# A change to a kernel

A Trainium2 kernel in raw Bass. Each change is traced through the code before it is run; then its result is given, and at the end why.

## The inputs

From the reference program:

~~~python
D_MODEL = 2048
BATCH = 1
SEQ = 256
DEPTH = 2
N_MIXERS = 2
N_ATT_LAYERS = (DEPTH + 1) // 2
N_REC_LAYERS = DEPTH // 2
NORM_EPS = 1e-6
MASK_VALUE = -1e30
LB_FLOOR = 1e-30
DILATED_GROUPS = ((128, 1), (512, 4), (2048, 16))
N_GROUPS = len(DILATED_GROUPS)
ATT_HEAD_DIM = 128
ATT_HEADS_PER_GROUP = D_MODEL // 256
ATT_BLOCK = 128
ROPE_THETA = 500000.0
ROPE_DIM = ATT_HEAD_DIM // 4
ATT_IN_WIDTH = N_GROUPS * 3 * ATT_HEADS_PER_GROUP * ATT_HEAD_DIM
ATT_OUT_WIDTH = ATT_HEADS_PER_GROUP * ATT_HEAD_DIM
HGRN_EXPAND = 128
HGRN_HEADS = D_MODEL // HGRN_EXPAND
HGRN_DK = HGRN_EXPAND
HGRN_DV = D_MODEL // HGRN_HEADS
HGRN_CHUNK = 16
HGRN_IN_WIDTH = 4 * D_MODEL
D_FF = 4 * D_MODEL
kernel_name = "hybrid_dilated_attn_hgrn2_trunk"
_drawn_inputs = setup_inputs
def setup_inputs(seed: int = 0) -> dict:
    key = jax.random.key(seed)
    ks = jax.random.split(key, 12)
    f32 = jnp.float32
    x = jax.random.normal(ks[0], (BATCH, SEQ, D_MODEL), f32)
    offsets = jax.random.randint(ks[1], (BATCH, 1), 0, 4096, dtype=jnp.int32)
    positions = offsets + jnp.arange(SEQ, dtype=jnp.int32)[None, :]
    norm_gains = 1.0 + 0.02 * jax.random.normal(ks[2], (DEPTH, 4, D_MODEL), f32)
    w_att_in = jax.random.normal(ks[3], (N_ATT_LAYERS, D_MODEL, ATT_IN_WIDTH), f32) * D_MODEL ** -0.5
    w_att_out = jax.random.normal(ks[4], (N_ATT_LAYERS, ATT_OUT_WIDTH, D_MODEL), f32) * ATT_OUT_WIDTH ** -0.5
    w_rec_in = jax.random.normal(ks[5], (N_REC_LAYERS, D_MODEL, HGRN_IN_WIDTH), f32) * D_MODEL ** -0.5
    rec_lower_bounds = 0.5 * jax.random.normal(ks[6], (N_REC_LAYERS, HGRN_HEADS * HGRN_DK), f32)
    rec_out_norm = 1.0 + 0.02 * jax.random.normal(ks[7], (N_REC_LAYERS, HGRN_DV), f32)
    w_rec_out = jax.random.normal(ks[8], (N_REC_LAYERS, HGRN_HEADS * HGRN_DV, D_MODEL), f32) * D_MODEL ** -0.5
    w_ff1 = jax.random.normal(ks[9], (DEPTH, D_MODEL, D_FF), f32) * D_MODEL ** -0.5
    w_ff2 = jax.random.normal(ks[10], (DEPTH, D_FF, D_MODEL), f32) * D_FF ** -0.5
    return {"x": x, "positions": positions, "norm_gains": norm_gains,
            "w_att_in": w_att_in, "w_att_out": w_att_out,
            "w_rec_in": w_rec_in, "rec_lower_bounds": rec_lower_bounds,
            "rec_out_norm": rec_out_norm, "w_rec_out": w_rec_out,
            "w_ff1": w_ff1, "w_ff2": w_ff2}
def setup_inputs(seed=0):
    import zlib
    import numpy as np
    out = dict(_drawn_inputs(seed))
    spreads = {}
    factors = {}
    for name, (base, spread) in spreads.items():
        noise = np.random.default_rng([zlib.crc32(name.encode()), seed]).standard_normal(out[name].shape)
        drawn = base * np.exp(spread * noise) if base else spread * noise
        out[name] = jnp.asarray(drawn.astype(out[name].dtype))
    for name, factor in factors.items():
        out[name] = (out[name] * factor).astype(out[name].dtype)
    return out
~~~

## The kernel

This version passes the check below. Parts that the changes do not touch are left out, as marked.

~~~python
from contextlib import ExitStack
import numpy as np
import concourse.bass as bass
from concourse import mybir
F32 = mybir.dt.float32
F32R = mybir.dt.float32r
I32 = mybir.dt.int32
U32 = mybir.dt.uint32
ALU = mybir.AluOpType
ACT = mybir.ActivationFunctionType
AX = mybir.AxisListType
P = 128
TOK = 256
HALVES = TOK // P
D = 2048
KC = D // P
# ... lines 17 to 23 stand in the diff
ATT_HEADS = 8
GROUPS = 3
DILATION = (1, 4, 16)
WINDOW = (128, 512, 2048)
ATT_W = 3 * P
ATT_BLOCK_TILES = KC // KK
ATT_TILES = GROUPS * ATT_BLOCK_TILES
HALF_ROPE = 16
ROPE_THETA = 500000.0
MASKED = -1e30
REC_HEADS = 16
REC_TILES = KC // KK
# ... lines 36 to 40 left out
FF_TILES = 8
EPS = 1e-6
AT_ATT = 0
AT_ATT_OUT = AT_ATT + ATT_HEADS * ATT_TILES
AT_FF0 = AT_ATT_OUT + ATT_HEADS // 4 * COLS * 2
AT_REC = AT_FF0 + FF_BLOCKS * 2 * FF_TILES
AT_REC_OUT = AT_REC + REC_HEADS * REC_TILES
AT_FF1 = AT_REC_OUT + REC_HEADS // 4 * COLS * 2
TILES = AT_FF1 + FF_BLOCKS * 2 * FF_TILES
class Steps:
    def __init__(self, eng, sem, base=0):
        self.eng, self.sem, self.base, self.count = eng, sem, base, 0
    def note(self, ins):
        ins.then_inc(self.sem, 1)
# ... lines 55 to 63 left out
def hybrid_trunk(nc, x, positions, norm_gains, pre_gains, lower_bound, rec_gain, s_att_in, s_att_out,
                 s_rec_in, s_rec_out, s_up, s_down, out):
    with ExitStack() as ctx:
# ... lines 67 to 75 left out
        u_hi = sb("u_hi", [P, KC, TOK], F32R)
        u_lo = sb("u_lo", [P, KC, TOK], F32R)
# ... lines 78 to 82 left out
        gain_pre = sb("gain_pre", [P, 4, KC])
        ident = sb("ident", [P, P])
# ... lines 85 to 140 left out
        pairB = psum("pairB", [P, HALVES, NB])
        pairS = psum("pairS", [P, HALVES, NB])
        bankX = psum("bankX", [P, NB])
        bankO = psum("bankO", [P, NB])
        turn_bank = [bankX[:], bankO[:], pairS[:, 0], pairS[:, 1]]
        def out_pair(b, n):
            if b == 0:
                return pairA if n % 2 else pairB
# ... lines 149 to 155 stand in the diff
        pos_in, bound_in, rgain_in = sem("pos_in"), sem("bound_in"), sem("rgain_in")
        pre_in, post_in = sem("pre_in"), sem("post_in")
# ... lines 158 to 172 left out
        NORM = [norm_sems(b) for b in range(5)]
# ... lines 174 to 198 left out
        y_add = [sem(f"y_add{b}") for b in range(4)]
# ... lines 200 to 207 left out
        def _(sp):
            def load(stream, width, index, base, i, per, t):
                slot = (base + t) % RAW
                at = index if isinstance(index, int) else sp.snap(index)
                if base + t >= RAW or not isinstance(i, int) or i:
                    sp.wait_ge(lo_made, i * per + (base + t - RAW + 1))
                src = stream[at] if isinstance(at, int) else stream[bass.ds(at, 1)].squeeze(0)
                sp.dma_start(raw[:, slot, 0:width], src).then_inc(landed[slot], 16)
            def mlp_loads(layer, base):
                for t in range(FF_TILES):
                    load(s_up, KK * NB, layer * P + t, base, 0, 0, t)
                with sp.Fori(0, FF_BLOCKS - 1) as i:
# ... lines 220 to 223 left out
                        load(s_down, KK * NB, i * FF_TILES + (layer * P + t),
                             base + 2 * FF_TILES, i, 2 * FF_TILES, t)
# ... lines 226 to 237 stand in the diff
            sp.dma_start(bounds[:, 0, :], lower_bound).then_inc(bound_in, 16)
            sp.dma_start(rgain[:], rec_gain).then_inc(rgain_in, 16)
            for t in range(RAW, ATT_TILES):
                load(s_att_in, KK * ATT_W, t, AT_ATT, 0, 0, t)
            with sp.Fori(1, ATT_HEADS) as hd:
                for t in range(ATT_TILES):
                    load(s_att_in, KK * ATT_W, hd * ATT_TILES + t, AT_ATT, hd, ATT_TILES, t)
            for t in range(AT_FF0 - AT_ATT_OUT):
                load(s_att_out, KK * NB, t, AT_ATT_OUT, 0, 0, t)
# ... lines 247 to 256 left out
            for c in range(COLS):
                for m in range(HALVES):
                    sp.wait_ge(NORM[4]["h_new"], HALVES * c + m + 1)
                    sp.dma_start(out_rows[:, m, c * NB:(c + 1) * NB],
                                 h[:, m, c * NB:(c + 1) * NB]).then_inc(out_sent, 16)
            sp.wait_ge(out_sent, 16 * COLS * HALVES)
        @block.gpsimd
        def _(pool):
# ... lines 265 to 289 left out
            for layer in range(2):
                pool.wait_ge(NORM[1 + 2 * layer]["h_new"], COLS * HALVES)
                for m in range(HALVES):
                    nc.gpsimd.memset(y[:, m, :], 0.0).then_inc(y_add[1 + 2 * layer], 1)
        @block.tensor
        def _(pe):
# ... lines 296 to 301 left out
            def tile(pair, s_hi, s_lo, chunk0, at, i, per, width, first, last, half_sem=None, free=None,
# ... lines 303 to 305 left out
                for m in range(HALVES):
                    if first and free is not None:
                        free(m)
                    if ready is not None:
                        ready(m)
                    for kk in range(KK):
                        k = chunk0 + kk
                        mm = three_pass(pair[:, m, 0:width], s_hi[:, k, m * P:(m + 1) * P],
                                        s_lo[:, k, m * P:(m + 1) * P], slot, kk, width,
                                        first and kk == 0, last and kk == KK - 1)
# ... lines 316 to 344 stand in the diff
                if g == 2:
                    pe.wait_ge(a_qk, hp * 3 + 1)
                bank = bankO if g == 1 else bankX
                for j in range(4):
                    src = az[:, j % 2, 3 * g + j // 2, :]
                    t = pe.transpose(bank[:, j * P:(j + 1) * P], src, ident[:])
# ... lines 351 to 387 left out
            def att_project(hd, prev):
                for t in range(ATT_TILES):
                    g, tb = divmod(t, ATT_BLOCK_TILES)
                    first_block = isinstance(hd, int) and hd == 0 and g == 0
                    tile(pairB if g == 1 else pairA, u_hi, u_lo, tb * KK, AT_ATT + t, hd, ATT_TILES, ATT_W,
                         tb == 0, tb == ATT_BLOCK_TILES - 1, a_half, att_block_free(hd, g),
                         (lambda m: wait_u(0, tb, m)) if first_block else None)
# ... lines 395 to 416 left out
            def out_tile(t, base, b, evac_sem, half_sem):
                kq, c, pr = t // 8, t // 2 % 4, t % 2
                n = t // 2
                def free(m):
                    if b == 0 and n < 2:
                        pe.wait_ge(evac_sem, 6 * ATT_HEADS - 3 + 2 * n + m)
                    elif b == 0:
                        pe.wait_ge(y_add[b], n - 1)
# ... lines 425 to 428 left out
                    elif n != 1:
                        pe.wait_ge(y_add[b], {2: 1, 3: 3, 5: 4}.get(n, n - 1))
                tile(out_pair(b, n), c_hi, c_lo, kq * 4 + pr * KK, base + t, 0, 0, NB, pr == 0, pr == 1,
                     half_sem, free)
# ... lines 433 to 439 stand in the diff
            hp = ATT_HEADS - 1
            for t in range(16):
# ... lines 442 to 465 left out
            def up(layer, base, i, t, first_block):
# ... lines 467 to 469 left out
                tile(pairA, u_hi, u_lo, t * KK, base + t, 0 if isinstance(i, int) else i, 2 * FF_TILES, NB,
                     t == 0, t == FF_TILES - 1, f_half[layer], free,
                     (lambda m: wait_u(1 + 2 * layer, t, m)) if first_block else None)
                if first_block:
                    turn_next(1 + 2 * layer, t)
            def turn_hidden(layer, i):
                for m in range(HALVES):
                    pe.wait_ge(f_hid[layer], i * 2 + (1 + m))
                    bank = bankO if m else bankX
# ... lines 479 to 481 left out
            def down(layer, base, i, t):
# ... lines 483 to 485 left out
                def free(m):
                    pe.wait_ge(y_add[1 + 2 * layer], i * 4 + (c + 1))
                last = isinstance(i, int) and i == FF_BLOCKS - 1
                tile(pairS if c % 2 else pairB, hid_hi, hid_lo, 4 * last + pr * KK, base + t,
                     0 if isinstance(i, int) else i, 2 * FF_TILES, NB, pr == 0, pr == 1,
# ... lines 491 to 497 stand in the diff
                    for t in range(FF_TILES):
# ... lines 499 to 524 left out
            def rec_scores(hp):
                pe.wait_ge(r_levels, hp + 1)
                for m in range(HALVES):
                    half, right = m * P, m * P // 2
# ... lines 529 to 555 left out
            def rec_mix(t, front, back):
                if t == 0 and front is not None:
                    rec_turn(front)
                if t == 0 and back is not None:
                    rec_pv(back)
                if t == 3 and back is not None:
                    rec_turn_out(back, last=front is None)
# ... lines 563 to 569 stand in the diff
                turn_next(2, t)
            def rec_project(hd, front, back):
                for t in range(REC_TILES):
                    tile(pairA, u_hi, u_lo, t * KK, AT_REC + t, hd, REC_TILES, NB, t == 0, t == REC_TILES - 1,
# ... lines 574 to 578 left out
            for t in range(32):
# ... lines 580 to 584 left out
                if t == 5:
                    pe.wait_ge(y_add[2], 2)
# ... lines 587 to 592 left out
        def _(act):
            def high(at, i, per, width=KK * NB):
                if isinstance(i, int) and i * per + at >= TILES:
                    return
                slot, rounds = at % RAW, per // RAW
                act.wait_ge(landed[slot], i * (16 * rounds) + 16 * (at // RAW + 1))
                if at >= SPLIT or not isinstance(i, int):
                    act.wait_ge(tiles_used, i * per + (at - SPLIT + 1))
                nc.scalar.activation(w_hi[:, at % SPLIT, 0:width], raw[:, slot, 0:width],
                                     ACT.Copy).then_inc(hi_made, 1)
            def square_y(b, c, count):
                n = NORM[b]
                if c == 0:
                    nc.scalar.activation(stat[:, 44 + b:45 + b], eps_col, ACT.Sqrt)
                act.wait_ge(y_add[b - 1], count)
                for m in range(HALVES):
                    if c == COLS - 1 and m:
                        act.wait_ge(y_add[b - 1], count + 1)
                    if c or m:
# ... lines 612 to 631 stand in the diff
                n = NORM[b]
                for m in range(HALVES):
                    q = c * HALVES + m
                    if b:
                        act.wait_ge(n["h_new"], q + 1)
# ... lines 637 to 640 left out
                    elif b:
                        act.wait_ge(n["ssq_y_made"], COLS * HALVES)
# ... lines 643 to 650 stand in the diff
                if t in (0, 1, 3, 5):
                    square_h(b, (t + 1) // 2)
                if t == 6:
                    act.wait_ge(NORM[b]["mean_h_made"], 1)
                    nc.scalar.activation(rstd_u, mean_h, ACT.Sqrt).then_inc(NORM[b]["root_h_made"], 1)
                    if b:
                        act.wait_ge(NORM[b]["gained"], COLS * HALVES)
                    act.dma_start(gain_post[:], post.partition_broadcast(P)).then_inc(post_in, 16)
            def att_evacuate(hd, g):
                pair = pairB if g == 1 else pairA
                for m in range(HALVES):
                    if m == 0:
                        act.wait_ge(a_half, hd * 3 + (g + 1))
                    else:
                        act.wait_ge(tiles_used, hd * ATT_TILES + (AT_ATT + (g + 1) * ATT_BLOCK_TILES))
                    nc.scalar.activation(az[:, m, 3 * g:3 * g + 3, :],
                                         pair[:, m, 0:ATT_W].rearrange("p (s n) -> p s n", s=3), ACT.Copy,
                                         scale=rstd_u[:, m:m + 1]).then_inc(a_evac, 1)
            def att_copy_v(hp):
                act.wait_ge(a_evac, hp * 6 + 6)
                for m in range(HALVES):
                    ins = nc.scalar.activation(a_v[:, m, :, :], az[:, m, 2:9:3, :], ACT.Copy)
                ins.then_inc(a_vcopied, 1)
            def att_copy_qk(hp, g):
                act.wait_ge(a_turned, hp * 3 + (g + 1))
                bank = bankO if g == 1 else bankX
                nc.scalar.activation(a_qkT[:, g, :], bank[:], ACT.Copy).then_inc(a_qk, 1)
# ... lines 678 to 682 left out
            def att_copy_pt(hp, m):
# ... lines 684 to 686 left out
                nc.scalar.activation(a_pT[:, 0:n], flat[:, 0:n], ACT.Copy).then_inc(a_pt, 1)
            def att_output(hp, m):
                act.wait_ge(a_pv, hp * 2 + (2 - m))
                act.wait_ge(a_rs, hp * 2 + (2 - m))
                nc.scalar.activation(a_o[:, m, :], bankO[:, m * P:(m + 1) * P], ACT.Copy,
                                     scale=a_rsum[:, m:m + 1]).then_inc(a_out, 1)
            def att_high(hp):
                act.wait_ge(a_oturned, hp + 1)
                dst = c_hi[:, hp, :] if isinstance(hp, int) else c_hi[:, bass.ds(hp, 1), :].squeeze(1)
                nc.scalar.activation(dst, bankX[:, 0:TOK], ACT.Copy).then_inc(a_ohi, 1)
            def att_head(hd, prev, last=False):
                for t in range(ATT_TILES):
# ... lines 699 to 720 left out
                    first_block = prev is None and t < ATT_BLOCK_TILES
                    if first_block:
                        first_before(0, t)
                    if prev is None and t == 13:
# ... lines 725 to 727 left out
                    if prev is None and t == 14:
                        act.wait_ge(bexp_in, 1)
                        nc.scalar.activation(bounds[:, 1, :], bounds[:, 1, :], ACT.Exp).then_inc(bexp_out, 1)
# ... lines 731 to 737 stand in the diff
                        high(AT_ATT + t + SPLIT, hd, ATT_TILES, KK * (NB if into_next else ATT_W))
# ... lines 739 to 746 stand in the diff
            att_head(ATT_HEADS - 1, ATT_HEADS - 2, last=True)
            hp = ATT_HEADS - 1
            for t in range(16):
# ... lines 750 to 764 left out
                    att_copy_pt(hp, 0)
                if t == 7:
# ... lines 767 to 772 stand in the diff
                    square_y(1, (t - 9) // 2, 5 + (t - 9) // 2)
            square_y(1, COLS - 1, 8)
            def hidden(layer, i, used):
                for m in range(HALVES):
                    if m == 0:
                        act.wait_ge(f_half[layer], i + 1)
                    else:
                        act.wait_ge(tiles_used, used)
                    nc.scalar.activation(m_h[:, m, :], pairA[:, m, :], ACT.Relu,
                                         scale=rstd_u[:, m:m + 1]).then_inc(f_relu[layer], 1)
# ... lines 783 to 785 left out
            def hidden_high(layer, i):
                for m in range(HALVES):
                    act.wait_ge(f_turned[layer], i * 2 + (1 + m))
                    bank = bankO if m else bankX
                    at = 4 * (isinstance(i, int) and i == FF_BLOCKS - 1)
                    nc.scalar.activation(hid_hi[:, at:at + 4, m * P:(m + 1) * P],
                                         bank[:].rearrange("p (k t) -> p k t", k=4),
                                         ACT.Copy).then_inc(f_hi[layer], 1)
# ... lines 794 to 800 stand in the diff
                    if t == FF_TILES - 1:
                        hidden(layer, 0, base + FF_TILES)
                    high(base + t + SPLIT, 0, 0)
                    first_after(b, t, norm_gains[layer, 3])
# ... lines 805 to 828 left out
            def rec_evacuate(hd):
                for m in range(HALVES):
# ... lines 831 to 834 left out
                    else:
                        act.wait_ge(tiles_used, hd * REC_TILES + (AT_REC + REC_TILES))
                    nc.scalar.activation(rz[:, m, :], pairA[:, m, :], ACT.Copy,
                                         scale=rstd_u[:, m:m + 1]).then_inc(r_evac, 1)
            def rec_sigmoids(hp):
# ... lines 840 to 842 left out
                nc.scalar.activation(r_q, bankX[:, 0:TOK], ACT.Copy).then_inc(r_qcopied, 1)
            def rec_values(hp):
# ... lines 845 to 847 left out
                nc.scalar.activation(r_v, rz[:, :, 2 * P:3 * P], ACT.Copy).then_inc(r_vcopied, 1)
                nc.scalar.activation(r_sgate, rz[:, :, 3 * P:4 * P], ACT.Sigmoid).then_inc(r_sgated, 1)
            def rec_across(hp):
                act.wait_ge(r_scored, hp + 1)
                nc.scalar.activation(r_A[:, TOK:3 * P], pairB[:, 0, TOK:3 * P], ACT.Copy).then_inc(r_across, 1)
# ... lines 853 to 859 left out
            def rec_high(hp):
                act.wait_ge(r_oturned, hp + 1)
                dst = c_hi[:, hp, :] if isinstance(hp, int) else c_hi[:, bass.ds(hp, 1), :].squeeze(1)
                nc.scalar.activation(dst, bankX[:, 0:TOK], ACT.Copy, scale=rgain[:, 0:1]).then_inc(r_ohi, 1)
# ... lines 864 to 874 left out
            def rec_head(hd, front, back):
                for t in range(REC_TILES):
                    first_block = isinstance(hd, int) and hd == 0
                    if first_block:
# ... lines 879 to 882 left out
                    high(AT_REC + t + SPLIT, hd, REC_TILES)
# ... lines 884 to 890 stand in the diff
            rec_head(1, 0, None)
            with act.Fori(2, REC_HEADS) as hd:
                rec_head(hd, hd - 1, hd - 2)
            for t in range(32):
                if t < 8:
# ... lines 896 to 901 stand in the diff
                    square_y(3, (t - 25) // 2, 13 + (t - 25) // 2)
            square_y(3, COLS - 1, 16)
# ... lines 904 to 906 left out
        def _(dve):
            V = nc.vector
            def low(at, i, per, width=KK * NB):
                if isinstance(i, int) and i * per + at >= TILES:
                    return
                dve.wait_ge(hi_made, i * per + (at + 1))
                V.tensor_tensor(w_lo[:, at % SPLIT, 0:width], raw[:, at % RAW, 0:width],
                                w_hi[:, at % SPLIT, 0:width].bitcast(F32), ALU.subtract).then_inc(lo_made, 1)
            def gain_y(b, c, halves=range(HALVES)):
# ... lines 916 to 919 left out
                for m in halves:
                    dve.wait_ge(n["ssq_y_made"], HALVES * c + m + 1)
                    V.tensor_tensor(y[:, m, cols], y[:, m, cols], gain_post[:, cols],
                                    ALU.mult).then_inc(n["gained"], 1)
            def root_y(b):
                n = NORM[b]
                s = Steps(dve, n["steps"])
                gain_y(b, COLS - 1, [0])
                dve.wait_ge(n["ssq_y_made"], COLS * HALVES)
                s.link(V.tensor_reduce(mean_y, ssq_y, AX.X, ALU.add))
# ... lines 930 to 962 stand in the diff
                    s.link(V.tensor_reduce(mean_h, ssq_h, AX.X, ALU.add))
                    V.tensor_scalar(mean_h, mean_h, 1.0 / D, EPS, ALU.mult, ALU.add).then_inc(n["mean_h_made"], 1)
# ... lines 965 to 978 stand in the diff
                dve.wait_ge(masks_ready, 1)
                dve.wait_ge(ident_ready, 1)
                onehot = carve(4608, 32)
                for g in range(GROUPS):
# ... lines 983 to 985 left out
                    s.link(V.tensor_reduce(onehot[:, 0:d], ident[:].rearrange("p (b r) -> p r b", r=d),
# ... lines 987 to 995 left out
            def setup_angles(s):
                half = HALF_ROPE
# ... lines 998 to 1039 left out
            def att_rotate(hp, s):
# ... lines 1041 to 1043 left out
                for m in range(HALVES):
# ... lines 1045 to 1054 left out
                    ins = V.tensor_tensor(qk(az[:, m, :, 16:32]), qk(cosx[:, :, 1, :]), qk(sinx[:, :, 0, :]),
# ... lines 1056 to 1060 left out
            def att_mask(hp, m, s):
# ... lines 1062 to 1069 left out
                V.tensor_scalar(a_max[:, m:m + 1], a_max[:, m:m + 1], -1.0, None,
                                ALU.mult).then_inc(a_maxed, 1)
# ... lines 1072 to 1074 left out
            def att_low(hp):
# ... lines 1076 to 1080 left out
                V.tensor_tensor(lo, bankX[:, 0:TOK], hi.bitcast(F32), ALU.subtract).then_inc(a_olo, 1)
            ATT_STEPS = 11
            def att_head(hd, prev, last=False):
                s = Steps(dve, a_steps, None if prev is None else prev * ATT_STEPS)
                setup = Steps(dve, v_setup)
                for t in range(ATT_TILES):
# ... lines 1087 to 1091 left out
                    if prev is not None:
# ... lines 1093 to 1100 left out
                        if t == 12:
                            att_rsum(prev, 0)
# ... lines 1103 to 1117 stand in the diff
                if half is not None:
                    dve.wait_ge(*half)
                    V.tensor_tensor(dst[:, 0, :], dst[:, 0, :], pair[:, 0, :], ALU.add).then_inc(y_add[b], 1)
                    between()
                    dve.wait_ge(tiles_used, used)
# ... lines 1123 to 1140 stand in the diff
            att_head(ATT_HEADS - 1, ATT_HEADS - 2, last=True)
            hp = ATT_HEADS - 1
# ... lines 1143 to 1166 left out
            def hidden_low(layer, i):
                for m in range(HALVES):
                    dve.wait_ge(f_hi[layer], i * 2 + (1 + m))
                    bank = bankO if m else bankX
                    at = 4 * (isinstance(i, int) and i == FF_BLOCKS - 1)
                    V.tensor_tensor(hid_lo[:, at:at + 4, m * P:(m + 1) * P],
                                    bank[:].rearrange("p (k t) -> p k t", k=4),
                                    hid_hi[:, at:at + 4, m * P:(m + 1) * P].bitcast(F32),
                                    ALU.subtract).then_inc(f_lo[layer], 1)
            def mlp(layer, base):
                b = 1 + 2 * layer
                root_y(b)
                first_blocks(b, base + SPLIT - 2)
# ... lines 1180 to 1186 stand in the diff
                            hidden_low(layer, i)
# ... lines 1188 to 1194 stand in the diff
                for t in range(2 * FF_TILES):
                    if t == 1:
                        hidden_low(layer, last - 1)
                    if t == FF_TILES + 4:
# ... lines 1199 to 1211 stand in the diff
                        low(at + t + SPLIT, 0, 0)
                    if t == 3:
# ... lines 1214 to 1228 left out
            def rec_level(hp, s, j, root_op):
# ... lines 1230 to 1234 left out
                def halves(v):
# ... lines 1236 to 1265 left out
            def rec_assemble(hp, s):
# ... lines 1267 to 1274 left out
                for j in range(MASK_LEVELS):
                    w = 1 << j
                    dst = rows.rearrange("p (m b two w) -> p m b two w", m=HALVES, two=2, w=w)[:, :, :, 1, :]
                    ins = V.tensor_tensor(dst, dst, r_prod[:, :, j * 64:(j + 1) * 64].rearrange(
# ... lines 1279 to 1304 left out
            def rec_output(hp, s):
                s.last()
                dve.wait_ge(r_gate, hp + 1)
                for m in range(HALVES):
                    ins = V.scalar_tensor_tensor(out=r_o[:, m, :], in0=bankO[:, m * P:(m + 1) * P],
                                                 scalar=r_rs[:, m:m + 1], in1=r_G[:, m, :],
                                                 op0=ALU.mult, op1=ALU.mult)
                ins.then_inc(r_out, 1)
            def rec_low(hp):
# ... lines 1314 to 1318 left out
                V.scalar_tensor_tensor(out=lo, in0=bankX[:, 0:TOK], scalar=rgain[:, 0:1], in1=hi.bitcast(F32),
                                       op0=ALU.mult, op1=ALU.subtract).then_inc(r_olo, 1)
# ... lines 1321 to 1338 left out
            def rec_head(hd, front, back):
                sf = Steps(dve, r_front_steps, None if front is None else front * REC_FRONT_STEPS)
                sb_ = Steps(dve, r_back_steps, None if back is None else back * REC_BACK_STEPS)
                for t in range(REC_TILES):
                    if isinstance(hd, int) and hd == 0:
                        first_before(2, t)
                    if isinstance(hd, int) and hd == 0 and t == 7:
                        V.memset(pairB[:, 0, :], 0.0).then_inc(zmem, 1)
                        dve.wait_ge(zmem, 1)
                        V.memset(r_A, 0.0).then_inc(r_olo, 1)
                    rec_mix(t, front, back, sf, sb_)
# ... lines 1350 to 1357 stand in the diff
            first_blocks(2, AT_REC + SPLIT - 2)
            dve.wait_ge(rgain_in, 16)
# ... lines 1360 to 1426 left out
~~~

## The check

Each version is built for the chip and then run in the instruction-level simulator with its race detector on. The run must end, and the outputs must be finite and agree with the reference within bounds. A version can fail by a data race, a semaphore race, a deadlock, NaN or inf, wrong values, a read of memory that it has not written, or a refusal by the build. The simulator fills memory that was never written with NaN and refuses most reads of bytes that still belong to an earlier tile. The race detector takes semaphore waits and drains, with what follows from them, as order. Queue order serves between TensorE's matmuls and transposes, except in the row-tile case below; on another engine it does not order a compute instruction's write after an earlier compute instruction's read, whatever the distance. It also counts as data races, when nothing orders them, two engines on one PSUM bank and 32-partition quadrant, reads included; two matmuls from different row tiles of one tiling mode into one bank and quadrant; and two Pool instructions in which different Q7 cores both read or both write the same 16 partitions, the cores being counted from each operand's start partition. A wait on an engine's compute instruction covers its earlier compute instructions. Most reads of SBUF or PSUM bytes last written under another tensor's name are refused, padding included.

## Change 1, to the kernel above

~~~diff
--- before.py
+++ after.py
@@ -17,7 +17,7 @@
 NB = 512
 KK = 2
 RAW = 8
-START_WARM = 16
+START_WARM = 10
 WARM = 20
 SPLIT = 4
 COLS = D // NB
@@ -149,7 +149,7 @@
             if n < 4:
                 return pairS if n == 1 else pairA
             return pairA if n % 2 else pairB
-        FIRST_SPLITS = [[2], [3], [4, 5], [6, 7]]
+        FIRST_SPLITS = [[3], [4, 5]]
         landed = [sem(f"landed{s}") for s in range(RAW)]
         hi_made, lo_made, tiles_used = sem("hi_made"), sem("lo_made"), sem("tiles_used")
         x_in = [sem(f"x_in{c}") for c in range(COLS)]
@@ -226,12 +226,11 @@
                 for t in range(FF_TILES):
                     load(s_down, KK * NB, layer * P + (FF_BLOCKS - 1) * FF_TILES + t,
                          base + (2 * FF_BLOCKS - 1) * FF_TILES, 0, 0, t)
+            sp.dma_start(gain_pre[:], pre_gains).then_inc(pre_in, 16)
             for c in range(COLS):
                 cols = slice(c * NB, (c + 1) * NB)
                 sp.dma_start(h[:, :, cols],
                              x.rearrange("(m p) d -> p m d", p=P)[:, :, cols]).then_inc(x_in[c], 16)
-                if c == 0:
-                    sp.dma_start(gain_pre[:], pre_gains).then_inc(pre_in, 16)
                 for t in ([0], [1, 2], [3, 4], [5, 6, 7])[c]:
                     load(s_att_in, KK * ATT_W, t, AT_ATT, 0, 0, t)
             sp.dma_start(pos_i[:], positions).then_inc(pos_in, 16)
@@ -316,29 +315,31 @@
                     if m == 0 and last and half_sem is not None:
                         mm.then_inc(half_sem, 1)
                 mm.then_inc(tiles_used, 1)
-            def turn_block(b, c):
+            def turn_chunks(b, t):
                 n = NORM[b]
-                for m in range(HALVES):
-                    q = c * HALVES + m
+                c = t // 2
+                for m in range(HALVES):
+                    u = HALVES * t + m
                     if b:
-                        pe.wait_ge(n["h_new"], q + 1)
+                        pe.wait_ge(n["h_new"], HALVES * c + m + 1)
                     else:
                         pe.wait_ge(x_in[c], 16)
-                    if q >= 4:
-                        pe.wait_ge(n["u_lo_made"], q - 3)
-                    for j in range(4):
-                        t = pe.transpose(turn_bank[q % 4][:, j * P:(j + 1) * P],
-                                         h[:, m, c * NB + j * P:c * NB + (j + 1) * P], ident[:])
-                    t.then_inc(n["turned"], 1)
+                    if u >= 4:
+                        pe.wait_ge(n["u_lo_made"], u - 3)
+                    for j in range(KK):
+                        k = KK * t + j
+                        ins = pe.transpose(turn_bank[u % 4][:, j * P:(j + 1) * P],
+                                           h[:, m, k * P:(k + 1) * P], ident[:])
+                    ins.then_inc(n["turned"], 1)
             def keep_warm(count):
                 for _ in range(count):
                     pe.matmul(bankX[:], u_hi[:, 0, 0:P], u_hi[:, 0:2, :].rearrange("p k t -> p (k t)"),
                               start=True, stop=True)
             def wait_u(b, t, m):
-                pe.wait_ge(NORM[b]["u_lo_made"], HALVES * (t * KK // 4) + m + 1)
+                pe.wait_ge(NORM[b]["u_lo_made"], HALVES * t + m + 1)
             def turn_next(b, t):
-                if t % 2 == 0 and t // 2 + 1 < COLS:
-                    turn_block(b, t // 2 + 1)
+                if t + 2 < KC // KK:
+                    turn_chunks(b, t + 2)
             def att_turn(hp, g):
                 if g == 0:
                     pe.wait_ge(a_rot, hp + 1)
@@ -433,7 +434,8 @@
             pe.wait_ge(ident_ready, 1)
             for _ in range(START_WARM):
                 pe.transpose(bankX[:, 0:P], ident[:], ident[:])
-            turn_block(0, 0)
+            for t in range(2):
+                turn_chunks(0, t)
             att_project(0, None)
             with pe.Fori(1, ATT_HEADS) as hd:
                 att_project(hd, hd - 1)
@@ -491,7 +493,8 @@
                      f_half[layer] if last and t == FF_TILES - 1 else None, free)
             def mlp(layer, base):
                 keep_warm(WARM)
-                turn_block(1 + 2 * layer, 0)
+                for t in range(2):
+                    turn_chunks(1 + 2 * layer, t)
                 for t in range(FF_TILES):
                     up(layer, base, 0, t, True)
                 with pe.Fori(0, FF_BLOCKS - 2) as i:
@@ -563,7 +566,8 @@
                 if t == 5 and front is not None:
                     rec_scores(front)
             keep_warm(WARM)
-            turn_block(2, 0)
+            for t in range(2):
+                turn_chunks(2, t)
             for t in range(REC_TILES):
                 tile(pairA, u_hi, u_lo, t * KK, AT_REC + t, 0, 0, NB, t == 0, t == REC_TILES - 1, r_half, None,
                      lambda m: wait_u(2, t, m))
@@ -612,20 +616,26 @@
                         act.wait_ge(n["ssq_y_made"], c * HALVES + m)
                     nc.scalar.activation(junk[:], y[:, m, c * NB:(c + 1) * NB], ACT.Square,
                                          accum_out=ssq_y[:, m, c:c + 1]).then_inc(n["ssq_y_made"], 1)
+            def out_first(b, base, t):
+                n = t // 2
+                if t % 2 and n < 4:
+                    act.wait_ge(tiles_used, base + t + 1)
+                    nc.scalar.activation(y[:, :, n * NB:(n + 1) * NB], out_pair(b, n)[:],
+                                         ACT.Copy).then_inc(y_add[b], 1)
             def root_y(b):
                 act.wait_ge(NORM[b]["mean_y_made"], 1)
                 nc.scalar.activation(rstd_y, mean_y, ACT.Sqrt).then_inc(NORM[b]["root_y_made"], 1)
-            def high_u(b, c):
+            def high_u(b, t):
                 n = NORM[b]
-                if c == 0 and b == 0:
+                if b == 0 and t == 0:
                     act.wait_ge(pre_in, 16)
                 for m in range(HALVES):
-                    q = c * HALVES + m
-                    act.wait_ge(n["turned"], q + 1)
-                    for j in range(4):
-                        k = 4 * c + j
+                    u = HALVES * t + m
+                    act.wait_ge(n["turned"], u + 1)
+                    for j in range(KK):
+                        k = KK * t + j
                         ins = nc.scalar.activation(u_hi[:, k, m * P:(m + 1) * P],
-                                                   turn_bank[q % 4][:, j * P:(j + 1) * P], ACT.Copy,
+                                                   turn_bank[u % 4][:, j * P:(j + 1) * P], ACT.Copy,
                                                    scale=gain_pre[:, b, k:k + 1])
                     ins.then_inc(n["u_hi_made"], 1)
             def square_h(b, c):
@@ -643,8 +653,8 @@
                     nc.scalar.activation(junk[:], h[:, m, c * NB:(c + 1) * NB], ACT.Square,
                                          accum_out=ssq_h[:, m, c:c + 1]).then_inc(n["ssq_h_made"], 1)
             def first_before(b, t):
-                if t % 2 == 0 and t // 2 + 1 < COLS:
-                    high_u(b, t // 2 + 1)
+                if t + 2 < KC // KK:
+                    high_u(b, t + 2)
                 if t == 7:
                     act.wait_ge(NORM[b]["rstd_u_made"], 1)
             def first_after(b, t, post):
@@ -731,7 +741,7 @@
                     if t % ATT_BLOCK_TILES == ATT_BLOCK_TILES - 1:
                         att_evacuate(hd, t // ATT_BLOCK_TILES)
                     into_next = last and t + SPLIT >= ATT_TILES
-                    if first_block and t < SPLIT:
+                    if first_block and t < 2:
                         for at in FIRST_SPLITS[t]:
                             high(at, 0, 0, KK * ATT_W)
                     else:
@@ -739,8 +749,10 @@
                     if first_block:
                         first_after(0, t, norm_gains[0, 1])
             high(0, 0, 0, KK * ATT_W)
-            high_u(0, 0)
+            for t in range(2):
+                high_u(0, t)
             high(1, 0, 0, KK * ATT_W)
+            high(2, 0, 0, KK * ATT_W)
             att_head(0, None)
             with act.Fori(1, ATT_HEADS - 1) as hd:
                 att_head(hd, hd - 1)
@@ -767,6 +779,7 @@
                     att_output(hp, 0)
                 if t == 8:
                     att_high(hp)
+                out_first(0, AT_ATT_OUT, t)
                 if t < 15:
                     high(AT_ATT_OUT + t + SPLIT, 0, 0)
                 if t in (9, 11, 13):
@@ -794,7 +807,8 @@
             def mlp(layer, base):
                 b = 1 + 2 * layer
                 root_y(b)
-                high_u(b, 0)
+                for t in range(2):
+                    high_u(b, t)
                 high(base + SPLIT - 1, 0, 0)
                 for t in range(FF_TILES):
                     first_before(b, t)
@@ -884,7 +898,8 @@
                     if first_block:
                         first_after(2, t, norm_gains[1, 1])
             root_y(2)
-            high_u(2, 0)
+            for t in range(2):
+                high_u(2, t)
             high(AT_REC + SPLIT - 1, 0, 0)
             act.wait_ge(rgain_in, 16)
             rec_head(0, None, None)
@@ -896,6 +911,7 @@
                     rec_mix(t, REC_HEADS - 1, REC_HEADS - 2)
                 elif t < 16:
                     rec_mix(t - 8, None, REC_HEADS - 1)
+                out_first(2, AT_REC_OUT, t)
                 if t < 31:
                     high(AT_REC_OUT + t + SPLIT, 0, 0)
                 if t in (25, 27, 29):
@@ -930,33 +946,35 @@
                 V.tensor_scalar(mean_y, mean_y, 1.0 / D, EPS, ALU.mult, ALU.add).then_inc(n["mean_y_made"], 1)
                 dve.wait_ge(n["root_y_made"], 1)
                 s.link(V.reciprocal(rstd_y, rstd_y))
-            def renew(b, c):
+            def renew(b, c, halves=range(HALVES)):
                 n = NORM[b]
                 cols = slice(c * NB, (c + 1) * NB)
-                for m in range(HALVES):
+                for m in halves:
                     dve.wait_ge(n["gained"], HALVES * c + m + 1)
                     V.scalar_tensor_tensor(out=h[:, m, cols], in0=y[:, m, cols],
                                            scalar=rstd_y[:, m:m + 1], in1=h[:, m, cols],
                                            op0=ALU.mult, op1=ALU.add).then_inc(n["h_new"], 1)
-            def low_u(b, c):
+            def low_u(b, t):
                 n = NORM[b]
-                if c == 0 and b == 0:
+                if b == 0 and t == 0:
                     dve.wait_ge(pre_in, 16)
                 for m in range(HALVES):
-                    q = c * HALVES + m
-                    dve.wait_ge(n["u_hi_made"], q + 1)
-                    for j in range(4):
-                        k, tokens = 4 * c + j, slice(m * P, (m + 1) * P)
-                        ins = V.scalar_tensor_tensor(out=u_lo[:, k, tokens],
-                                                     in0=turn_bank[q % 4][:, j * P:(j + 1) * P],
+                    u = HALVES * t + m
+                    dve.wait_ge(n["u_hi_made"], u + 1)
+                    for j in range(KK):
+                        k = KK * t + j
+                        ins = V.scalar_tensor_tensor(out=u_lo[:, k, m * P:(m + 1) * P],
+                                                     in0=turn_bank[u % 4][:, j * P:(j + 1) * P],
                                                      scalar=gain_pre[:, b, k:k + 1],
-                                                     in1=u_hi[:, k, tokens].bitcast(F32),
+                                                     in1=u_hi[:, k, m * P:(m + 1) * P].bitcast(F32),
                                                      op0=ALU.mult, op1=ALU.subtract)
                     ins.then_inc(n["u_lo_made"], 1)
             def first_before(b, t):
                 n = NORM[b]
-                if t % 2 == 0 and t // 2 + 1 < COLS:
-                    low_u(b, t // 2 + 1)
+                if t + 2 < KC // KK:
+                    low_u(b, t + 2)
+                if b and t in (1, 3):
+                    renew(b, (t + 3) // 2)
                 if t == 6:
                     s = Steps(dve, n["steps"], 2 if b else 0)
                     dve.wait_ge(n["ssq_h_made"], COLS * HALVES)
@@ -965,14 +983,13 @@
                 if t == 7:
                     dve.wait_ge(n["root_h_made"], 1)
                     V.reciprocal(rstd_u, rstd_u).then_inc(n["rstd_u_made"], 1)
-            def first_after(b, t):
-                if b and t in (1, 3):
-                    renew(b, (t + 3) // 2)
             def first_blocks(b, at):
                 renew(b, 0)
                 gain_y(b, COLS - 1, [1])
-                low_u(b, 0)
-                renew(b, 1)
+                renew(b, 1, [0])
+                for t in range(2):
+                    low_u(b, t)
+                renew(b, 1, [1])
                 for t in range(2):
                     low(at + t, 0, 0)
             def setup_masks(s):
@@ -1103,15 +1120,13 @@
                         if t == 17:
                             att_low(prev)
                     into_next = last and t + SPLIT >= ATT_TILES
-                    if prev is None and t < SPLIT:
+                    if prev is None and t < 2:
                         for at in FIRST_SPLITS[t]:
                             low(at, 0, 0, KK * ATT_W)
                     else:
                         low(AT_ATT + t + SPLIT, hd, ATT_TILES, KK * (NB if into_next else ATT_W))
-                    if prev is None and t < ATT_BLOCK_TILES:
-                        first_after(0, t)
                 assert prev is None or s.count == ATT_STEPS, s.count
-            def add_y(b, c, pair, used, fresh, before, half=None, between=None):
+            def add_y(b, c, pair, used, before, half=None, between=None):
                 dst = y[:, :, c * NB:(c + 1) * NB]
                 if before is not None:
                     dve.wait_ge(y_add[b], before)
@@ -1123,18 +1138,17 @@
                     V.tensor_tensor(dst[:, 1, :], dst[:, 1, :], pair[:, 1, :], ALU.add).then_inc(y_add[b], 1)
                     return
                 dve.wait_ge(tiles_used, used)
-                if fresh:
-                    V.tensor_copy(dst, pair[:]).then_inc(y_add[b], 1)
-                else:
-                    V.tensor_tensor(dst, dst, pair[:], ALU.add).then_inc(y_add[b], 1)
+                V.tensor_tensor(dst, dst, pair[:], ALU.add).then_inc(y_add[b], 1)
             def out_add(b, base, t, half=None, between=None):
-                if t % 2:
-                    n = t // 2
-                    add_y(b, n % 4, out_pair(b, n), base + t + 1, n < 4, n if n >= 4 else None, half,
+                n = t // 2
+                if t % 2 and n >= 4:
+                    add_y(b, n % 4, out_pair(b, n), base + t + 1, n, half,
                           between)
             low(0, 0, 0, KK * ATT_W)
-            low_u(0, 0)
+            for t in range(2):
+                low_u(0, t)
             low(1, 0, 0, KK * ATT_W)
+            low(2, 0, 0, KK * ATT_W)
             att_head(0, None)
             with dve.Fori(1, ATT_HEADS - 1) as hd:
                 att_head(hd, hd - 1)
@@ -1180,7 +1194,6 @@
                 for t in range(FF_TILES):
                     first_before(b, t)
                     low(base + t + SPLIT, 0, 0)
-                    first_after(b, t)
                 with dve.Fori(0, FF_BLOCKS - 2) as i:
                     for t in range(2 * FF_TILES):
                         if t == 1:
@@ -1188,7 +1201,7 @@
                         if t >= FF_TILES and t % 2:
                             c = (t - FF_TILES) // 2
                             add_y(b, c, pairS if c % 2 else pairB,
-                                  i * (2 * FF_TILES) + (base + FF_TILES + t + 1), False, i * 4 + (c + 2))
+                                  i * (2 * FF_TILES) + (base + FF_TILES + t + 1), i * 4 + (c + 2))
                         low(base + FF_TILES + t + SPLIT, i, 2 * FF_TILES)
                 last = FF_BLOCKS - 1
                 at = base + (2 * last - 1) * FF_TILES
@@ -1199,13 +1212,13 @@
                         hidden_low(layer, last)
                     if t >= FF_TILES and t % 2:
                         c = (t - FF_TILES) // 2
-                        add_y(b, c, pairS if c % 2 else pairB, at + t + 1, False, (last - 1) * 4 + c + 2)
+                        add_y(b, c, pairS if c % 2 else pairB, at + t + 1, (last - 1) * 4 + c + 2)
                     low(at + t + SPLIT, 0, 0)
                 at += 2 * FF_TILES
                 for t in range(FF_TILES):
                     if t % 2:
                         c = t // 2
-                        add_y(b, c, pairS if c % 2 else pairB, at + t + 1, False, 4 * last + c + 2,
+                        add_y(b, c, pairS if c % 2 else pairB, at + t + 1, 4 * last + c + 2,
                               (f_half[layer], FF_BLOCKS + 1) if t == FF_TILES - 1 else None,
                               lambda: gain_y(b + 1, 2, [1]))
                     if t < FF_TILES - 2:
@@ -1350,8 +1363,6 @@
                     if t != 3:
                         for at in ([3, 4] if t == 4 else [t]):
                             low(AT_REC + at + SPLIT, hd, REC_TILES)
-                    if isinstance(hd, int) and hd == 0:
-                        first_after(2, t)
                 assert front is None or sf.count == REC_FRONT_STEPS, sf.count
                 assert back is None or sb_.count == REC_BACK_STEPS, sb_.count
             root_y(2)
~~~

### Trace

1. Hunks in order.
 - `START_WARM` 16 to 10; `FIRST_SPLITS` becomes `[[3], [4, 5]]`; the `gain_pre` DMA moves ahead of the x loads.
 - PE: `turn_block` (4 transposes per half, 8 units per norm) becomes `turn_chunks` (2 transposes, 16 units). Banks are `turn_bank[u % 4]`: bankX, bankO, pairS0, pairS1. `wait_u` and `turn_next` are rescaled, and two chunks precede each norm's tiles.
 - ACT: new `out_first` copies the first four output pairs into `y` and increments `y_add`; `high_u` goes per chunk; the splits start one tile earlier.
 - DVE: `renew` takes halves; `low_u` goes per chunk; renews 2 and 3 move into `first_before`; `add_y` loses `fresh`; `out_add` keeps only n >= 4.

2. Weight splits, first block. ACT and DVE both do tiles 0, 1, 2, then t=0: 3, t=1: 4 and 5, t=2: 0+2+4 = 6, t=3: 7, t=4: 8. No tile is skipped or doubled, and both engines use the same order, so `hi_made >= at + 1` stays exact. `high(2)` and `high(3)` fill fresh slots. `high(5)` at t=1 waits `tiles_used >= 2`. Does tile 1 depend on anything ACT has yet to do? It needs `w_lo` slot 1 and `u_lo_made` 3 and 4, both made before `att_head`. Closed.

3. Unit counts. `turn_chunks(b,t)` signals u = 2t, 2t+1. `high_u` waits `turned >= u + 1`, `low_u` waits `u_hi_made >= u + 1`, and `wait_u` waits `2t + m + 1`. First: tile 0 waits 1, 2. Middle: tile 3 waits 7, 8. Last: tile 7 waits 15, 16. These cover chunks 2t and 2t+1, which `tile` reads from `chunk0 = t * KK`.

4. Bank reuse. Unit 4 goes to bankX and waits `u_lo_made >= 1`, unit 0's DVE read; DVE had waited for ACT through `u_hi_made`. Unit 15 goes to pairS1 and waits 12, which is unit 11. ACT and DVE read one bank one after the other. At tile 7 PE has waited for 16, so `turn_hidden` on bankX and bankO and `down` on pairS start after all turn reads.

5. Units 2 and 3 now enter pairS before tile 0. Could an old reader still be there? For b=0 nothing has used it. For b > 0 PE waits `h_new >= 1` first. That `renew` follows every DVE add of the preceding phase, and its `gained` wait follows `ssq_y_made`, so earlier ACT reads are covered too; a wait on an engine's compute instruction covers its earlier compute instructions. PE's own earlier writes are in order, since the Trainium skill's TensorE page states that matmuls start and complete in program order. No race.

6. Progress for b > 0. PE turns chunks 0 and 1 (h_new 1, 2). ACT makes units 0 to 3. DVE does `renew(b,0)`, gain, `renew(b,1,[0])`, `low_u` 0 and 1, `renew(b,1,[1])`, then two lows. After tile 0 PE turns chunk 2, waiting `h_new` 3 and 4, which DVE gives without needing chunk 2. Chunk 4 follows tile 2 and waits 5, 6; `renew(b,2)` comes at DVE t=1. Chunk 6 follows tile 4 and waits 7, 8; renew 3 comes at t=3. Chunk 7 follows tile 5 and waits `u_lo_made` 11, 12, from `low_u(b,5)` at DVE t=3. `gained` needs 3 for `renew(b,1,[0])` and 8 for the last; gain c=3 half 1 precedes both. No cycle.

7. `square_h(0,c)` on ACT needs x landed. Printed lines show no `x_in` wait for b=0, and 637-640 are left out. At t=1, c=1: `high_u(0,3)` has just waited on transposes that followed `x_in[1]`. At t=3, c=2: `high_u(0,5)`. At t=5, c=3: `high_u(0,7)`. Each block's landing is covered through `turned`.

8. `renew` in `first_before` writes blocks 2 and 3 of `h` while PE reads blocks 0 and 1 and ACT squares 0 or 1. Columns are disjoint. The Pool memset of `y` still waits for `h_new` 8, hence after all renews.

9. In rec head 0 DVE skips its low at t=3 and does two at t=4. `low_u(2,6)` at t=4 needs chunk 6, turned after tile 4; tile 4's low was done at t=0 and its u at t=2. No cycle.

10. `out_first`. Does it bring ACT a new wait? It waits `tiles_used >= base + t + 1`; the following `high(base + t + SPLIT)` waits `at - SPLIT + 1`, the same number. No stronger wait results. The source is `[P,2,512]` fp32 PSUM, the destination SBUF `y` of that shape, which ScalarE may read and write.

11. Does PE now wait on an ACT point that waits on PE? For b=0, n=2 (tile 4) waits `y_add` 1 from ACT t=1; n=3 (tile 6) needs t=3; n=4 (tile 8) needs t=5; n=5 (tile 10) needs t=7, whose `att_output` wants P·V work of head 7, which must precede tile 8 anyway. For b=2, n=3 (tile 6) waits 3 from ACT t=5, and the PE stage at t=5 waits 2 from ACT t=3. Printed PE rec work sits at t = 0, 3 and 5. ACT's `rec_mix` is left out, so its waits at t <= 5 cannot be read; nothing printed shows one on later PE work.

12. Pair reuse. b=0, n=4 into pairB waits 3, the copy of n=2. b=2: n=2 waits 1 (n=0, pairA), n=3 waits 3 (n=2), n=5 waits 4 (n=3). One copy reads both halves, so the increment covers both banks. Lines 425-428 are left out, so the n=0 and n=4 cases cannot be fully seen.

13. `y_add` now has two incrementers. ACT gives 1 to 4; DVE's first add (n=4) waits `before = 4`. Hence 5 onward comes only after 4, and no wait can be met by a mixture. `square_y` counts 5.. and 13.. are unchanged.

14. Old users of `y` before ACT writes it for b=2: DVE `renew(2,3)` precedes lows that the PE tiles wait for, and `tiles_used` carries that to ACT. ACT's own earlier squares are ordered through `ssq_y_made`, DVE and PE. For b=0 the same chain covers any DVE setup work. DVE loses `tiles_used` waits at t = 1, 3, 5, 7, but `low` is guarded by `hi_made`, itself behind `tiles_used`.

15. `add_y` calls. The loop passes `(b, c, pair, used, before)`; the last adds `half, between`; `out_add` passes n as `before`. All positions match the new signature. The `half` branch still gives two increments, so 8 and 9 for b=0.

16. Weighing: no fault is found. The riskiest new access is the ACT write of `y` from pairs that PE rewrites, closed by `act.wait_ge(tiles_used, base + t + 1)`, the `y_add` waits in `free` and, for b=2, `pe.wait_ge(y_add[2], 2)` at t=5. Remaining doubt lies in the unseen `rec_mix` waits. The forecast is a pass.

Verdict before the run: it passes the check (chance of passing: 86 in 100).

### Result

The version passed the check.

## Why change 1 passed

A near version failed with a data race:

~~~text
PsumBankConflict: PSUM bank conflict (core 0): DVE READ(bankX) and the earlier Activation READ(bankX) both use PSUM bank 6, partitions 0-31, and nothing orders them: the earlier instruction is Activation instruction #7 and engine DVE is only synchronized with Activation instructions through #3.
Prior Instruction I-4736 : ACT Activation out=[dt.float32r@u_hi_set+768:[[4096, 128], [1, 128]]] in=[dt.float32@bankX_set+384:[[512, 128], [1, 128]], 0, dt.float32@gain_pre_set+3:[[64, 128], [1, 1]], 0] func=ActivationFunctionType.Copy  update:S[n0_u_hi_made]++1
[cut]
~~~

From that version to this one (the hunks that bear on the fault; 10 others are left out):

~~~diff
--- before.py
+++ after.py
@@ -316,18 +316,20 @@
                         mm.then_inc(half_sem, 1)
                 mm.then_inc(tiles_used, 1)
-            def turn_block(b, c):
+            def turn_chunks(b, t):
                 n = NORM[b]
-                for m in range(HALVES):
-                    q = c * HALVES + m
+                c = t // 2
+                for m in range(HALVES):
+                    u = HALVES * t + m
                     if b:
-                        pe.wait_ge(n["h_new"], q + 1)
+                        pe.wait_ge(n["h_new"], HALVES * c + m + 1)
                     else:
                         pe.wait_ge(x_in[c], 16)
-                    if q >= 4:
-                        pe.wait_ge(n["u_lo_made"], 4 * (c - 2) + 3 + m)
-                    for j in range(4):
-                        t = pe.transpose(turn_bank[q % 4][:, j * P:(j + 1) * P],
-                                         h[:, m, c * NB + j * P:c * NB + (j + 1) * P], ident[:])
-                    t.then_inc(n["turned"], 1)
+                    if u >= 4:
+                        pe.wait_ge(n["u_lo_made"], u - 3)
+                    for j in range(KK):
+                        k = KK * t + j
+                        ins = pe.transpose(turn_bank[u % 4][:, j * P:(j + 1) * P],
+                                           h[:, m, k * P:(k + 1) * P], ident[:])
+                    ins.then_inc(n["turned"], 1)
             def keep_warm(count):
                 for _ in range(count):
@@ -621,16 +626,17 @@
                 act.wait_ge(NORM[b]["mean_y_made"], 1)
                 nc.scalar.activation(rstd_y, mean_y, ACT.Sqrt).then_inc(NORM[b]["root_y_made"], 1)
-            def high_u(b, c):
+            def high_u(b, t):
                 n = NORM[b]
-                if c == 0 and b == 0:
+                if b == 0 and t == 0:
                     act.wait_ge(pre_in, 16)
-                for t in (2 * c, 2 * c + 1):
-                    for m in range(HALVES):
-                        act.wait_ge(n["turned"], c * HALVES + m + 1)
-                        for k in (KK * t, KK * t + 1):
-                            ins = nc.scalar.activation(u_hi[:, k, m * P:(m + 1) * P],
-                                                       turn_bank[(c * HALVES + m) % 4][:, k % 4 * P:(k % 4 + 1) * P],
-                                                       ACT.Copy, scale=gain_pre[:, b, k:k + 1])
-                        ins.then_inc(n["u_hi_made"], 1)
+                for m in range(HALVES):
+                    u = HALVES * t + m
+                    act.wait_ge(n["turned"], u + 1)
+                    for j in range(KK):
+                        k = KK * t + j
+                        ins = nc.scalar.activation(u_hi[:, k, m * P:(m + 1) * P],
+                                                   turn_bank[u % 4][:, j * P:(j + 1) * P], ACT.Copy,
+                                                   scale=gain_pre[:, b, k:k + 1])
+                    ins.then_inc(n["u_hi_made"], 1)
             def square_h(b, c):
                 n = NORM[b]
@@ -946,23 +955,23 @@
                                            scalar=rstd_y[:, m:m + 1], in1=h[:, m, cols],
                                            op0=ALU.mult, op1=ALU.add).then_inc(n["h_new"], 1)
-            def low_u(b, c):
+            def low_u(b, t):
                 n = NORM[b]
-                if c == 0 and b == 0:
+                if b == 0 and t == 0:
                     dve.wait_ge(pre_in, 16)
-                for t in (2 * c, 2 * c + 1):
-                    for m in range(HALVES):
-                        dve.wait_ge(n["u_hi_made"], HALVES * t + m + 1)
-                        for k in (KK * t, KK * t + 1):
-                            bank, tokens = turn_bank[(c * HALVES + m) % 4], slice(m * P, (m + 1) * P)
-                            ins = V.scalar_tensor_tensor(out=u_lo[:, k, tokens],
-                                                         in0=bank[:, k % 4 * P:(k % 4 + 1) * P],
-                                                         scalar=gain_pre[:, b, k:k + 1],
-                                                         in1=u_hi[:, k, tokens].bitcast(F32),
-                                                         op0=ALU.mult, op1=ALU.subtract)
-                        ins.then_inc(n["u_lo_made"], 1)
+                for m in range(HALVES):
+                    u = HALVES * t + m
+                    dve.wait_ge(n["u_hi_made"], u + 1)
+                    for j in range(KK):
+                        k = KK * t + j
+                        ins = V.scalar_tensor_tensor(out=u_lo[:, k, m * P:(m + 1) * P],
+                                                     in0=turn_bank[u % 4][:, j * P:(j + 1) * P],
+                                                     scalar=gain_pre[:, b, k:k + 1],
+                                                     in1=u_hi[:, k, m * P:(m + 1) * P].bitcast(F32),
+                                                     op0=ALU.mult, op1=ALU.subtract)
+                    ins.then_inc(n["u_lo_made"], 1)
             def first_before(b, t):
                 n = NORM[b]
-                if t % 2 == 0 and t // 2 + 1 < COLS:
-                    low_u(b, t // 2 + 1)
+                if t + 2 < KC // KK:
+                    low_u(b, t + 2)
                 if b and t in (1, 3):
                     renew(b, (t + 3) // 2)
~~~

The place most likely to break is PSUM bank sharing between the ScalarE and VectorE reads of the turned chunks. The deciding rule is in the check's text and the Trainium skill's PSUM page: two engines on one bank and quadrant collide, reads included.

In the near version `turn_block` put four chunks of one half into one bank, while `u_hi_made` counted two chunks. ACT read bankX for k=0, 1, then bankO, then bankX again for k=2, 3. DVE waited only `HALVES * t + m + 1`, which is 1 for its first read of bankX. The message fits: ACT #7 reads `bankX_set+384` with `gain_pre_set+3`, so k=3, m=0. DVE is synchronized through #3, likely the k=1 copy that gives the first increment. The exact DVE instruction is likely one of its k=0, 1 reads.

Now a unit is the two chunks in `turn_bank[u % 4]`, and the increment follows ACT's last read of it, so `dve.wait_ge(n["u_hi_made"], u + 1)` covers the bank. ACT returns to bankX only at unit 4. It waits `turned` 5, and those transposes follow `pe.wait_ge(n["u_lo_made"], u - 3)`, which is 1, DVE's last read of unit 0.

On a chip. No chip run of this version is shown, and a pass in the simulator leaves that open.

The trace in hindsight. The forecast was right. Step 4 decided it: "ACT and DVE read one bank one after the other", with reuse gated by `u - 3`; it did not spell out that each increment must cover ACT's last read of the bank.

Step 8 is false in "ACT squares 0 or 1": `square_h(b, 2)` runs at t=3, where `renew(b, 3)` runs, so block 2 can be in use; it is still disjoint from block 3.

Step 11 says without support that head 7's P·V "must precede tile 8 anyway": `kq * 4 + pr * KK` gives tile 8 chunks 4 and 5, and head 7's chunk is first read by tile 9, which is still before the tile 10 wait in question. Step 11 also left `rec_mix` unseen, and step 12 left lines 425-428 unseen; the pass settles both for the checker.

To carry over. When the unit that a semaphore counts is made smaller, check that the PSUM bank shrinks with it, or that the second engine waits for a later count: the increment it waits for should follow the first engine's last read of that bank before the second engine reads it.
